# A change to a kernel

A Trainium2 kernel in raw Bass. Each change is traced through the code before it is run; then its result is given, and at the end why.

## The inputs

From the reference program:

~~~python
D_MODEL = 1024
BATCH = 1
SEQ = 256
DEPTH = 2
GRID_W = 64
RMS_EPS = 1e-6
NA_HEADS = 8
NA_HEAD_DIM = 64
NA_WIDTH = NA_HEADS * NA_HEAD_DIM
NA_KR = 8
NA_KC = 16
NA_QC = 16
NA_KCB = 2 * NA_QC
NA_NCB = GRID_W // NA_QC
FN_GROUPS = 8
FN_GROUP_DIM = 64
FN_WIDTH = FN_GROUPS * FN_GROUP_DIM
EVEN_IN = 3 * NA_WIDTH + FN_WIDTH
EVEN_MIX = NA_WIDTH + FN_WIDTH
ML_HEADS = 8
ML_QK_DIM = 64
ML_V_DIM = 128
ML_QK_WIDTH = ML_HEADS * ML_QK_DIM
ML_WIDTH = ML_HEADS * ML_V_DIM
ML_CHUNK = 64
ODD_IN = 2 * ML_QK_WIDTH + 2 * ML_WIDTH + 4 * ML_HEADS
MOE_GROUPS = 4
MOE_EXPERTS_PER_GROUP = 8
MOE_EXPERTS = MOE_GROUPS * MOE_EXPERTS_PER_GROUP
MOE_TOP_K = 2
MOE_FF = 512
MOE_BLOCK = 256
N_EVEN = (DEPTH + 1) // 2
N_ODD = DEPTH // 2
kernel_name = 'hybrid_natten_fnet_mlstm_hmoe_encoder'
_drawn_inputs = setup_inputs
def setup_inputs(seed: int = 0) -> dict:
    key = jax.random.key(seed)
    ks = jax.random.split(key, 21)
    nrm = lambda k, shape, scale: scale * jax.random.normal(k, shape, jnp.float32)
    gate_base = jnp.asarray([0.0, 3.0, 0.0, 3.0], jnp.float32)[None, :, None]
    od_gate_bias = (gate_base + nrm(ks[9], (N_ODD, 4, ML_HEADS), 0.1)).reshape(N_ODD, 4 * ML_HEADS)
    return {
        'x': nrm(ks[0], (BATCH, SEQ, D_MODEL), 1.0),
        'ev_norm': 1.0 + nrm(ks[1], (N_EVEN, D_MODEL), 0.05),
        'ev_w_in': nrm(ks[2], (N_EVEN, D_MODEL, EVEN_IN), D_MODEL ** -0.5),
        'ev_q_gain': 1.0 + nrm(ks[3], (N_EVEN, NA_HEAD_DIM), 0.05),
        'ev_k_gain': 1.0 + nrm(ks[4], (N_EVEN, NA_HEAD_DIM), 0.05),
        'ev_rel_bias': nrm(ks[5], (N_EVEN, NA_HEADS, 2 * NA_KR - 1, 2 * NA_KC - 1), 0.1),
        'ev_w_out': nrm(ks[6], (N_EVEN, EVEN_MIX, D_MODEL), EVEN_MIX ** -0.5),
        'od_norm': 1.0 + nrm(ks[7], (N_ODD, D_MODEL), 0.05),
        'od_w_in': nrm(ks[8], (N_ODD, D_MODEL, ODD_IN), D_MODEL ** -0.5),
        'od_gate_bias': od_gate_bias,
        'od_h_gain': 1.0 + nrm(ks[10], (N_ODD, ML_WIDTH), 0.05),
        'od_w_out': nrm(ks[11], (N_ODD, ML_WIDTH, D_MODEL), ML_WIDTH ** -0.5),
        'moe_norm': 1.0 + nrm(ks[12], (DEPTH, D_MODEL), 0.05),
        'moe_w_rg': nrm(ks[13], (DEPTH, D_MODEL, MOE_GROUPS), D_MODEL ** -0.5),
        'moe_b_rg': nrm(ks[14], (DEPTH, MOE_GROUPS), 0.01),
        'moe_w_re': nrm(ks[15], (DEPTH, D_MODEL, MOE_EXPERTS), D_MODEL ** -0.5),
        'moe_b_re': nrm(ks[16], (DEPTH, MOE_EXPERTS), 0.01),
        'moe_w_gate': nrm(ks[17], (DEPTH, MOE_EXPERTS, D_MODEL, MOE_FF), D_MODEL ** -0.5),
        'moe_w_up': nrm(ks[18], (DEPTH, MOE_EXPERTS, D_MODEL, MOE_FF), D_MODEL ** -0.5),
        'moe_w_down': nrm(ks[19], (DEPTH, MOE_EXPERTS, MOE_FF, D_MODEL), MOE_FF ** -0.5),
    }
def setup_inputs(seed=0):
    import zlib
    import numpy as np
    out = dict(_drawn_inputs(seed))
    spreads = {}
    factors = {}
    for name, (base, spread) in spreads.items():
        noise = np.random.default_rng([zlib.crc32(name.encode()), seed]).standard_normal(out[name].shape)
        drawn = base * np.exp(spread * noise) if base else spread * noise
        out[name] = jnp.asarray(drawn.astype(out[name].dtype))
    for name, factor in factors.items():
        out[name] = (out[name] * factor).astype(out[name].dtype)
    return out
~~~

## The kernel

This version passes the check below. Parts that the changes do not touch are left out, as marked.

~~~python
from contextlib import ExitStack
import numpy as np
import concourse.bass as bass
from concourse import mybir
P = 128
F32 = mybir.dt.float32
I32 = mybir.dt.int32
ALU = mybir.AluOpType
ACT = mybir.ActivationFunctionType
AX = mybir.AxisListType.X
ENG = mybir.EngineType
D = 1024
T = 256
TT = T // P
DC = D // P
EPS = 1e-6
GRID_W = 64
HEADS = 8
# ... lines 19 to 26 left out
GROUPS, PER_GROUP, FF = 4, 8, 512
EXPERTS = GROUPS * PER_GROUP
ROUTE = GROUPS + EXPERTS
CR = P // 2
QUAD = 4
QUADS = EXPERTS // QUAD
CAP = P // QUAD
MAX_ROUNDS = T // CAP
DN_ROWS = FF // P
COLS = D // QUAD
SLOTS = 11
SLOT = 4096
PIECES = 3 * EXPERTS
LOOP_AT = EXPERTS // 2
STATIC = EXPERTS - 1
APART = (0, STATIC - 1)
# ... lines 43 to 45 left out
C_IDENT = 0
C_TRI = C_IDENT + P
# ... lines 48 to 51 left out
C_COMMON = C_THR + MAX_ROUNDS
# ... lines 53 to 98 left out
def build(nc, a, out):
    ctx = ExitStack()
    with ctx:
        def sb(name, width, dt=F32):
            return ctx.enter_context(nc.sbuf_tensor(name, [P, width], dt))
        def sem(name):
            return ctx.enter_context(nc.semaphore(name))
        mem = sb("mem", SLOTS * SLOT + AREA)
        x = sb("x", TT * D)
# ... lines 108 to 110 left out
        cst = sb("cst", C_COMMON)
# ... lines 112 to 117 left out
        psum = ctx.enter_context(nc.psum_tensor("psum", [P, 8, 512], F32))
# ... lines 119 to 127 left out
        area = mem[:, SLOTS * SLOT:SLOTS * SLOT + AREA]
        x3 = x[:, :].rearrange("p (t d) -> p t d", t=TT)
        x_in = slot(6)[:, 0:TT * D].rearrange("p (t d) -> p t d", t=TT)
# ... lines 131 to 136 left out
        ident = cst[:, C_IDENT:C_TRI]
        tri = cst[:, C_TRI:C_ONES]
        ones = cst[:, C_ONES:C_SLOTID]
        slotid = cst[:, C_SLOTID:C_RANKW]
        rankw = cst[:, C_RANKW:C_THR]
        thr = cst[:, C_THR:C_COMMON]
# ... lines 143 to 148 stand in the diff
            return bank(p + 4 if n == 2 else p)
        n_a = 4 + 2
        n_c = 6 + 2
        ORDER_C = (0, 1, 4, 5, 2, 3)
        BANK_C = (4, 2, 4, 6, 4, 6)
        DENSE = {"A": (0, 1, 2, 3, 8, 9), "C": (8, 9, 10, 0, 1, 2, 7, 8)}
        RING = {"B": tuple(range(SLOTS)), "D": (0, 4, 1, 2, 3, 9, 6, 10, 5, 7, 8)}
        landed = [sem(f"landed_{n}") for n in range(SLOTS)]
        used = {ph: sem(f"used_{ph}") for ph in "ABCD"}
        total, arrived = [0] * SLOTS, {}
        for ph, n_loads in (("A", n_a), ("B", PIECES), ("C", n_c), ("D", PIECES)):
            for j in range(n_loads):
# ... lines 161 to 167 stand in the diff
        def piece_slot(ph, n):
            return slot(RING[ph][n % SLOTS])
        def place(e):
            return e if e < LOOP_AT else e + 1
        def dense_source(ph, j):
            w_in, w_out, order = ((a["ev_w_in"], a["ev_w_out"], range(4)) if ph == "A"
                                  else (a["od_w_in"], a["od_w_out"], ORDER_C))
            w, b = (w_in, order[j]) if j < len(order) else (w_out, j - len(order))
            rows = "(p c) n -> p c n" if ph == "C" and j < len(order) else "(c p) n -> p c n"
            return w[0, :, b * 512:(b + 1) * 512].rearrange(rows, p=P)
# ... lines 178 to 184 stand in the diff
        s_x = sem("x_ready")
        s_xd = sem("x_dealt")
        s_ssq = sem("squares_summed")
        s_ms = sem("mean_square_ready")
# ... lines 189 to 194 left out
        s_out = sem("out_stored")
# ... lines 196 to 225 left out
        both_layers = {n: sem(n) for n in
                       ("logits", "gsub", "gexp", "esub", "eexp", "rank", "count", "mask", "rounds", "sel", "gsel", "disp",
                        "xT_a", "xT_v", "silu", "hT", "gtp", "gtc", "y", "done", "final_a", "final_v")}
        ms = [{**moe_sems(l), **both_layers} for l in range(2)]
# ... lines 230 to 259 left out
        A = {**carve(area, [("bias", BIAS_ROWS * HEADS * GRID_W), ("st", 160), ("PT2", TT * T)]),
# ... lines 261 to 275 left out
        M = {**carve(area[:, 0:DC * T], [("xT", DC * P), ("GT", TT * P), ("y", COLS), ("sg", P), ("h", P),
# ... lines 277 to 323 left out
        xT_m = M["xT"].rearrange("p (c s) -> p c s", c=DC)
        hT_m = M["hT"].rearrange("p (k s) -> p k s", k=DN_ROWS)
        h_m = M["h"].rearrange("p (n k) -> p k n", k=DN_ROWS)
        rk3 = M["rank"].rearrange("p (t e) -> p t e", t=TT)
        G3 = M["G"].rearrange("p (t e) -> p t e", t=TT)
        def acc(g):
            return bank(g).rearrange("p (t n) -> p t n", t=TT), x3[:, :, g * COLS:(g + 1) * COLS]
        def x_by_rows(g):
            q = COLS // DC
            return x3.rearrange("p t (c q) -> p t q c", c=DC)[:, :, g * q:(g + 1) * q, :]
        def acc_and_x(l, g):
            if l == 1:
                return acc(g)
# ... lines 337 to 339 left out
        def _(sp):
            sp.dma_start(ident, a["c_common"][:, C_IDENT:C_TRI]).then_inc(s_load["ident"], 16)
            sp.dma_start(x_in[:, 0], a["x"][0, 0:P, :]).then_inc(s_load["x"], 16)
            for j in range(n_a):
                dst = dense_slot("A", j).rearrange("p (c n) -> p c n", c=DC)
                if j == 0:
                    src = dense_source("A", j)
                    for k in range(3):
                        sp.dma_start(dst[:, 2 * k:2 * k + 2], src[:, 2 * k:2 * k + 2]).then_inc(s_first[k], 16)
                    sp.dma_start(x_in[:, 1], a["x"][0, P:2 * P, :]).then_inc(s_load["x_low"], 16)
                    sp.dma_start(dst[:, 6:DC], src[:, 6:DC]).then_inc(arrived["A", 0][0], 16)
                    continue
                sp.dma_start(dst, dense_source("A", j)).then_inc(arrived["A", j][0], 16)
                if j == 3:
                    sp.dma_start(cst[:, C_TRI:C_COMMON], a["c_common"][:, C_TRI:C_COMMON]).then_inc(s_load["cst"], 16)
            def load(l, kind, e, to):
                name, rows = (("moe_w_gate", DC), ("moe_w_up", DC), ("moe_w_down", DN_ROWS))[kind]
                return sp.dma_start(to.rearrange("p (e f) -> p e f", e=1),
# ... lines 358 to 368 stand in the diff
                s = ms[l]
                n0 = 3 * LOOP_AT
                sp.wait_ge(used[ph], n0 + 3 - SLOTS)
                sp.wait_ge(s["rounds"], l + 1)
                extra = sp.value_load(extra_i[0:1, l:l + 1], min_val=0, max_val=EXPERTS * (MAX_ROUNDS - 1))
                with sp.Fori(0, extra + 1) as i:
                    e = sp.snap((i + STATIC) % EXPERTS)
                    sp.wait_ge(s["more_slots"], i + 1)
                    sp.sem_inc(s_free, 1)
                    for kind in range(3):
                        load(l, kind, e, piece_slot(ph, n0 + kind)).then_inc(s["more_landed"], 16)
            for n in range(PIECES):
# ... lines 381 to 384 left out
                if n < 4:
                    sp.wait_ge(used["A"], n + 1)
                elif n == 4:
                    sp.wait_ge(s_qms, 1)
                elif n == 5:
                    sp.wait_ge(s_sc, HP)
                    sp.wait_ge(s_f2, 2)
                elif n == 6:
# ... lines 393 to 395 left out
                elif n == 7:
                    sp.wait_ge(s_o, HP)
                elif n < 10:
# ... lines 399 to 405 stand in the diff
                if j < 6:
                    sp.wait_ge(used["B"], PIECES - SLOTS + 1 + j)
                elif j == 6:
                    sp.wait_ge(used["B"], PIECES)
                else:
                    sp.wait_ge(used["C"], 1)
                sp.dma_start(dense_slot("C", j).rearrange("p (c n) -> p c n", c=DC),
                             dense_source("C", j)).then_inc(arrived["C", j][0], 16)
            for n in range(PIECES):
                if n // 3 == LOOP_AT:
                    if n % 3 == 0:
                        last_and_more("D", 1)
                    continue
                if n == 0:
                    sp.wait_ge(used["C"], 4)
                elif n == 1:
                    sp.wait_ge(s_qTp["C"], 4)
                    sp.wait_ge(s_dl, HEADS)
                elif n < 4:
                    sp.wait_ge(used["C"], n + 3)
                elif n == 4:
                    sp.wait_ge(s_st, HEADS // 2)
                elif n == 5:
                    sp.wait_ge(s_nu, HEADS // 2)
                elif n == 6:
                    sp.wait_ge(s_nu, HEADS)
                    sp.wait_ge(s_hb, 2 * HEADS)
                elif n == 7:
                    sp.wait_ge(s_nu, HEADS)
                elif n == 8:
                    sp.wait_ge(s_hn, 2 * HEADS)
# ... lines 437 to 443 stand in the diff
                sp.wait_ge(ms[1]["final_v"], 2 * TT + g // 2 + 1)
                sp.dma_start(out[0].rearrange("(t p) d -> p t d", p=P)[:, :, g * COLS:(g + 1) * COLS],
                             acc(g)[1]).then_inc(s_out, 16)
            sp.wait_ge(s_out, 64)
        @block.gpsimd
        def _(pool):
            def bcast(row, n):
                return row.rearrange("(o n) -> o n", o=1).broadcast_to([P, n])
            pool.wait_ge(s_load["x"], 16)
            pool.wait_ge(s_load["x_low"], 16)
            for t in range(TT):
                pool.tensor_copy(x3[:, t].rearrange("p (c q) -> p c q", c=DC),
                                 x_in[:, t].rearrange("p (q c) -> p c q", c=DC)).then_inc(s_xd, 1)
            pool.wait_ge(*arrived["A", 3])
            for r in range(2):
                for k in range(BIAS_ROWS):
                    base = (k + 5 - r) * REL_C + (REL_C // 2 - (GRID_W - 1))
                    src = bass.AP(tensor=a["ev_rel_bias"].tensor, offset=base,
                                  ap=[[1, GRID_W], [REL_SIZE, HEADS], [1, GRID_W]])
                    pool.dma_start(bias_a[GRID_W * r:GRID_W * (r + 1), k], src).then_inc(s_load["bias"], 16)
# ... lines 464 to 492 left out
            pool.wait_ge(used["B"], PIECES)
            pool.dma_start(C["lcst"], a["c_layer1"]).then_inc(s_load["lc1"], 16)
        @block.scalar
        def _(act):
# ... lines 497 to 502 left out
            def norm(n):
                sq = SQ[n]
                for t in range(TT):
# ... lines 506 to 509 left out
                    nc.scalar.activation(sq[:, t * D:(t + 1) * D], (x3 if n else x_in)[:, t], ACT.Square,
                                         accum_out=small[:, 8 + t:9 + t]).then_inc(s_ssq, 1)
                if n % 2:
                    act.wait_ge(s_load["gmoe"], 32)
                    for p in (2, 3):
                        act.wait_ge(s_xTp, 4 * n + p + 1)
                        nc.scalar.copy(xnT_of(n)[:, 2 * p:2 * p + 2, :],
# ... lines 517 to 524 left out
            def moe(ph, l):
                s = ms[l]
# ... lines 527 to 531 left out
                def copy_chunks(q):
                    act.wait_ge(s["disp"], 2 * (QUADS * l + q) + 2)
                    for c in range(DC // 2):
                        nc.scalar.activation(xT_m[:, c], bank(6)[:, c * P:(c + 1) * P], ACT.Copy,
                                             scale=g_moe[l][:, c:c + 1]).then_inc(s["xT_a"], 1)
                def last_and_more():
                    act.wait_ge(s["rounds"], l + 1)
                    extra = act.value_load(extra_i[0:1, l:l + 1], min_val=0, max_val=EXPERTS * (MAX_ROUNDS - 1))
                    with act.Fori(0, extra + 1) as i:
                        act.wait_ge(s["more_pe"], i * 4 + 1)
                        for c in range(DC):
                            nc.scalar.activation(xT_m[:, c, 0:CAP], bank(6)[:, c * CAP:(c + 1) * CAP], ACT.Copy,
# ... lines 544 to 546 left out
                        nc.scalar.copy(M["GT"], bank(6)[:, 0:T]).then_inc(s["more_act"], 1)
                        act.wait_ge(s["more_pe"], i * 4 + 4)
                        nc.scalar.copy(M["y"], bank(5)[:, 0:COLS]).then_inc(s["more_act"], 1)
                for e in range(STATIC):
                    if e == LOOP_AT:
# ... lines 552 to 558 stand in the diff
                    if e % QUAD == QUAD - 1 and e + 1 != LOOP_AT:
                        copy_chunks((e + 1) // QUAD)
                    act.wait_ge(used[ph], 3 * place(e) + 3)
                    nc.scalar.copy(M["y"], bank(5)[:, 0:COLS]).then_inc(s["y"], 1)
                act.wait_ge(s["done"], l + 1)
                for part in range(TT if l == 0 else 1):
                    for g in (1, 3):
                        total_g, x_g = acc_and_x(l, g)
                        if l == 0:
                            total_g, x_g = total_g[:, part], x_g[:, part]
                        nc.scalar.copy(x_g, total_g).then_inc(s["final_a"], 1)
            norm(0)
            for k, name in enumerate(("ev_q_gain", "ev_k_gain")):
                for half in range(2):
                    act.dma_start(small[64 * half:64 * half + 64, k:k + 1],
                                  a[name].rearrange("o d -> d o")).then_inc(s_load["qkgain"], 16)
            for b in range(4):
                act.wait_ge(used["A"], b + 1)
# ... lines 577 to 593 left out
            def copy_f1(c):
                act.wait_ge(s_f1, c + 1)
                nc.scalar.copy(AB[:, c, 0:2 * HALF], mbank(6 + c % 2)[:, 0:2 * HALF]).then_inc(s_f1c, 1)
            def copy_probsT(h):
# ... lines 598 to 600 left out
                nc.scalar.copy(PT_a(h).rearrange("p (g j) -> p g j", j=GRID_W)[:, :, ::-1],
# ... lines 602 to 622 left out
            act.wait_ge(s_load["cst"], 16)
# ... lines 624 to 626 left out
            def copy_u(j):
                act.wait_ge(used["C"], j + 1)
                b = ORDER_C[j]
                src = mbank(BANK_C[j])
# ... lines 631 to 677 left out
            for h in range(HEADS):
# ... lines 679 to 686 left out
                    copy_hT(1)
                elif h > 3:
                    copy_hT(h - 2)
            h_roots(HEADS - 1)
            copy_hT(HEADS - 2)
            copy_hT(HEADS - 1)
            moe("D", 1)
            for g in (1, 3):
                act.wait_ge(ms[1]["final_a"], 2 * TT + g // 2 + 1)
                act.dma_start(out[0].rearrange("(t p) d -> p t d", p=P)[:, :, g * COLS:(g + 1) * COLS],
                              acc(g)[1]).then_inc(s_out, 16)
            act.wait_ge(s_out, 64)
        @block.vector
        def _(dve):
            V = nc.vector
            chain = [0]
            def join(n):
                chain[0] += n
                dve.wait_ge(dvc, chain[0])
# ... lines 706 to 708 left out
            def norm(n):
# ... lines 710 to 735 left out
                V.tensor_scalar(small[:, 10:12], small[:, 8:10], 1.0 / D, EPS, ALU.mult, ALU.add).then_inc(s_ms, 1)
# ... lines 737 to 744 left out
            def out_proj(ph):
                q = 512 // DC
                for nb in range(2):
                    for t in range(TT):
                        dve.wait_ge(s_proj[ph], 2 * nb + t + 1)
                        dst = x3[:, t].rearrange("p (c q) -> p c q", c=DC)[:, :, nb * q:(nb + 1) * q]
# ... lines 751 to 755 left out
            def moe(ph, l):
# ... lines 757 to 763 left out
                dve.wait_ge(s_load["cst"], 16)
# ... lines 765 to 819 left out
                def select(q):
                    for t in range(TT):
                        for k in range(QUAD):
                            e = QUAD * q + k
                            if e == STATIC:
                                continue
                            ins = V.tensor_scalar(Ss_m[:, t, k], slotid[:, 0:CAP], rk3[:, t, e:e + 1], inv_rms(t),
                                                  ALU.is_equal, ALU.mult)
                            if e in (QUAD * q + QUAD - 1, STATIC - 1):
                                ins.then_inc(s["sel"], 1)
                def select_gates(e):
                    for t in range(TT):
                        V.tensor_scalar(Gs_m[:, t], slotid[:, 0:CAP].unsqueeze(1).broadcast_to([P, QUAD, CAP]),
                                        rk3[:, t, e:e + 1], G3[:, t, e:e + 1], ALU.is_equal, ALU.mult).then_inc(s["gsel"], 1)
                def copy_chunks(q):
                    dve.wait_ge(s["disp"], 2 * (QUADS * l + q) + 1)
                    for c in range(DC // 2, DC):
                        V.tensor_scalar(xT_m[:, c], bank(7)[:, c % 4 * P:(c % 4 + 1) * P],
                                        g_moe[l][:, c:c + 1], None, ALU.mult).then_inc(s["xT_v"], 1)
                for t in range(TT):
                    link(V.tensor_tensor(Ss_m[:, t], slotid[:, 0:CAP].unsqueeze(1).broadcast_to([P, QUAD, CAP]),
                                         rk3[:, t, 0:QUAD].unsqueeze(2).broadcast_to([P, QUAD, CAP]), ALU.is_equal))
# ... lines 842 to 853 left out
                link(V.tensor_tensor(G3, w3[6], w3[7], ALU.add))
                select_gates(0)
                dve.wait_ge(s["count"], l + 1)
                link(V.reduce_max(st[:, 30:31], bank(5)[:, 64:96], AX))
# ... lines 858 to 865 stand in the diff
                    dve.wait_ge(s["rounds"], l + 1)
                    extra = dve.value_load(extra_i[0:1, l:l + 1], min_val=0, max_val=EXPERTS * (MAX_ROUNDS - 1))
                    with dve.Fori(0, extra + 1) as i:
                        e = dve.snap((i + STATIC) % EXPERTS)
                        first = dve.snap(((i + STATIC) // EXPERTS) * CAP)
                        dve.wait_ge(s["more_done"], i + 1)
                        for t in range(TT):
                            here = rk3[:, t, bass.ds(e, 1)].broadcast_to([P, CAP])
                            gate = G3[:, t, bass.ds(e, 1)].unsqueeze(2).broadcast_to([P, QUAD, CAP])
                            one = M["work"][:, t * CAP:(t + 1) * CAP]
                            V.tensor_tensor(one, here, slotid[:, bass.ds(first, CAP)], ALU.is_equal).then_inc(s["more_dve"], 1)
                            dve.wait_ge(s["more_dve"], i * 8 + (3 * t + 1))
                            V.tensor_scalar(Ss_m[:, t, 0], one, inv_rms(t), None, ALU.mult).then_inc(s["more_dve"], 1)
                            V.tensor_tensor(Gs_m[:, t], one.unsqueeze(1).broadcast_to([P, QUAD, CAP]), gate,
# ... lines 880 to 885 left out
                for e in range(STATIC):
                    q, k = divmod(e, QUAD)
                    if e == LOOP_AT:
                        last_and_more()
                        select(q)
# ... lines 891 to 897 stand in the diff
                    if k == 1 and q + 1 < QUADS and e + 3 != LOOP_AT:
                        select(q + 1)
                dve.wait_ge(s["done"], l + 1)
                for part in range(TT if l == 0 else 1):
                    for g in (0, 2):
                        total_g, x_g = acc_and_x(l, g)
                        if l == 0:
                            total_g, x_g = total_g[:, part], x_g[:, part]
                        V.tensor_copy(x_g, total_g).then_inc(s["final_v"], 1)
                if l == 0:
                    for part in range(TT):
                        dve.wait_ge(s["final_v"], 2 * (part + 1))
                        dve.wait_ge(s["final_a"], 2 * (part + 1))
                        dve.sem_inc(s_x, 1)
            V.memset(mixT_a[:, 0:2, :], 0.0).then_inc(s_warm, 1)
            dve.wait_ge(s_gr, 1)
            V.tensor_copy(g_cols[:, :], mbank(3)[:, 0:G_ROWS]).then_inc(s_gc, 1)
            dve.wait_ge(s_load["ident"], 16)
            V.tensor_tensor(fold_r, ident[:, 0:ROUTE], ident[:, CR:CR + ROUTE], ALU.add).then_inc(s_gc, 1)
# ... lines 917 to 919 left out
            for b in range(4):
                dve.wait_ge(used["A"], b + 1)
# ... lines 922 to 935 left out
                if b == 2:
                    for p in range(4):
                        dve.wait_ge(s_qTp["A"], p + 1)
                        dst = qkT_a[:, 2 * p:2 * p + 2, :].rearrange("p c (r j) -> p (c r) j", j=GRID_W)
                        src = mbank(p).rearrange("p (g j) -> p g j", j=GRID_W)
                        if p < 2:
                            V.tensor_scalar(dst[:, :, ::-1], src, small[:, 0:1], NA_DH ** -0.5,
                                            ALU.mult, ALU.mult).then_inc(s_qT["A"], 1)
                        else:
                            V.tensor_scalar(dst, src, small[:, 1:2], None, ALU.mult).then_inc(s_qT["A"], 1)
# ... lines 946 to 965 left out
            def copy_f2(c):
                dve.wait_ge(s_f2, c + 1)
                src = mbank(6 + c).rearrange("p (c t) -> p c t", c=2)
                dst = mixT_a[:, HP + 2 * c:HP + 2 * c + 2]
                V.tensor_copy(dst[:, :, 0:HALF], src[:, :, 0:HALF])
                V.tensor_copy(dst[:, :, HALF:T][:, :, ::-1], src[:, :, HALF:T]).then_inc(s_f2c, 1)
# ... lines 972 to 997 left out
            def copy_u(j):
                dve.wait_ge(used["C"], j + 1)
                b = ORDER_C[j]
                src = mbank(BANK_C[j] + 1)
# ... lines 1002 to 1125 left out
        def _(pe):
            def mm(out_, lhsT, rhs, start=True, stop=True):
                return nc.tensor.matmul(out_, lhsT, rhs, start=start, stop=stop)
# ... lines 1129 to 1143 left out
            def dense_block(ph, j, lhs, b0, chunk0=None, chunk_sem=s_xTv, midway=None):
                pe.wait_ge(*arrived[ph, j])
# ... lines 1146 to 1153 left out
                last.then_inc(used[ph], 1)
# ... lines 1155 to 1161 left out
            def first_block(b0):
                w = dense_slot("A", 0).rearrange("p (c n) -> p c n", c=DC)
                first_x_T(0)
                for t in range(TT):
                    for c in range(DC):
                        if t == 0:
                            pe.wait_ge(s_xTv, c + 1)
                            if c % 2 == 0:
                                pe.wait_ge(*((s_first[c // 2], 16) if c < 6 else arrived["A", 0]))
                        elif c % 4 == 0:
                            pe.wait_ge(s_xTv, DC + c // 4 + 1)
                        last = mm(bank(b0 + t), xnT_of(0)[:, c, t * P:(t + 1) * P], w[:, c, :], c == 0, c == DC - 1)
                        if t == 0 and c == 4:
                            first_x_T(1)
                last.then_inc(used["A"], 1)
            def moe(ph, l):
                s = ms[l]
# ... lines 1179 to 1181 left out
                for c in range(DC):
                    if c == DC // 2 or c == DC // 2 + 2:
                        pe.wait_ge(s_xTa, 2 * l + c // 2 - 1)
                    elif c % 2 == 0:
# ... lines 1186 to 1188 left out
                    last = mm(bank(6)[o:o + CR, 0:T], w, xnT_of(1)[:, c, :], c < 2, c >= DC - 2)
                last.then_inc(s_lp, 1)
                def x_to_sum(g):
                    return mm(bank(g).rearrange("p (t q c) -> p t q c", t=TT, c=DC), ident, x_by_rows(g))
                def half_to_sum(g, t):
                    return nc.tensor.matmul(bank(g)[:, t * COLS:(t + 1) * COLS].rearrange("p (q c) -> p q c", c=DC), ident,
                                            x_by_rows(g)[:, t], start=t == 0, stop=True, skip_group_check=True)
                pe.wait_ge(s_load["cst"], 16)
                mm(bank(7)[:, 0:2 * P], ident, cst[:, 0:2 * P])
                pe.wait_ge(s_lpc, l + 1)
                for t in range(TT):
                    last = mm(bank(4 + t)[:, 0:ROUTE], M["Ss"][:, t * P:(t + 1) * P], fold_r)
# ... lines 1201 to 1206 left out
                mm(rank[:, 0:32], tri, m3[:, 0])
                mm(rank[:, 32:64], ones, m3[:, 0], True, False)
                mm(rank[:, 32:64], tri, m3[:, 1], False, True).then_inc(s["rank"], 1)
                mm(count, ones, m3[:, 0], True, False)
                mm(count, ones, m3[:, 1], False, True).then_inc(s["count"], 1)
                half_to_sum(QUAD - 1, 0)
                def gather(out_, c, rhs):
                    for t in range(TT):
# ... lines 1215 to 1227 stand in the diff
                        if ready is not None:
                            ready(r)
                        for g in range(QUAD):
                            w = g_slot[:, r * FF + g * P:r * FF + (g + 1) * P]
                            both = bass.AP(tensor=w.tensor, offset=w.offset,
                                           ap=[list(w.ap[0]), [u_slot.offset - g_slot.offset, 2], [1, P]])
# ... lines 1234 to 1245 stand in the diff
                    return last
                def gates_T():
                    for t in range(TT):
                        last = nc.tensor.transpose(bank(6)[:, t * P:(t + 1) * P],
                                                   M["Gs"][:, t * P:(t + 1) * P], ident)
                    return last
                def combine(half_done=None):
                    for t in range(TT):
                        for g in range(QUAD):
                            last = nc.tensor.matmul(bank(g)[:, t * COLS:(t + 1) * COLS], M["GT"][g * CAP:(g + 1) * CAP, t * P:(t + 1) * P],
                                                    M["y"][g * CAP:(g + 1) * CAP, :], start=False, stop=True,
                                                    skip_group_check=True)
                        if t == 0 and half_done is not None:
                            last.then_inc(half_done, 1)
                    return last
                def gather_quad(q):
                    if q == 0:
                        for half in (1, 0):
                            for t in range(TT):
                                if half:
                                    pe.wait_ge(s["sel"], TT * QUADS * l + t + 1)
                                for c in range(4):
                                    last = nc.tensor.matmul(bank(6 + half)[:, c * P:(c + 1) * P],
                                                            x3[:, t, (4 * half + c) * P:(4 * half + c + 1) * P],
# ... lines 1270 to 1274 left out
                    for half in (1, 0):
                        if half == 0:
                            pe.wait_ge(s["gtc"], STATIC * l + QUAD * q)
# ... lines 1278 to 1281 left out
                def last_and_more():
                    g_slot, u_slot, d_slot = (piece_slot(ph, 3 * LOOP_AT + kind) for kind in range(3))
                    pe.wait_ge(s["rounds"], l + 1)
                    extra = pe.value_load(extra_i[0:1, l:l + 1], min_val=0, max_val=EXPERTS * (MAX_ROUNDS - 1))
                    with pe.Fori(0, extra + 1) as i:
                        pe.wait_ge(s["more_dve"], i * 8 + 6)
                        for c in range(DC):
                            last = gather(bank(6)[:, c * CAP:(c + 1) * CAP], c, [Ss_m[:, t, 0] for t in range(TT)])
# ... lines 1290 to 1295 left out
                        down(d_slot).then_inc(s["more_pe"], 1)
                        pe.wait_ge(s["more_act"], i * 11 + 11)
                        combine(s["more_slots"]).then_inc(s["more_done"], 1)
                for e in range(STATIC):
                    q, k = divmod(e, QUAD)
                    def chunk_ready(r):
                        pe.wait_ge(s["xT_v" if r >= DC // 2 else "xT_a"], (QUADS * l + q) * DC // 2 + r % 4 + 1)
                    n = 3 * place(e)
                    if e == LOOP_AT:
                        pe.wait_ge(s["y"], STATIC * l + e)
                        pe.wait_ge(s["gtc"], STATIC * l + e)
                        combine().then_inc(s["more_done"], 1)
                        last_and_more()
                    if e in (0, LOOP_AT):
# ... lines 1310 to 1316 stand in the diff
                                chunk_ready if k == 0 else None).then_inc(used[ph], 5 if e == LOOP_AT else 2)
                    if e not in (0, LOOP_AT):
                        pe.wait_ge(s["y"], STATIC * l + e)
                        pe.wait_ge(s["gtc"], STATIC * l + e)
                        combine()
                    pe.wait_ge(s["gsel"], TT * (STATIC * l + e + 1))
# ... lines 1323 to 1339 stand in the diff
                pe.wait_ge(s["y"], STATIC * (l + 1))
                pe.wait_ge(s["gtc"], STATIC * (l + 1))
                combine().then_inc(s["done"], 1)
            pe.wait_ge(s_warm, 1)
            for _ in range(2):
                mm(bank(6).rearrange("p (c t) -> p c t", c=2), mixT_a[:, 0, 0:P], mixT_a[:, 0:2, :])
            pe.wait_ge(s_load["ident"], 16)
            pe.wait_ge(s_load["gains"], 32)
            nc.tensor.transpose(mbank(3)[:, 0:G_ROWS], g_rows[0:G_ROWS, :], ident[0:G_ROWS, 0:G_ROWS]).then_inc(s_gr, 1)
            first_block(4)
# ... lines 1350 to 1358 left out
            def scores(hp):
                if hp >= 2:
                    pe.wait_ge(s_mx, 2 * hp - 2)
                for t in range(TT):
                    for h in (2 * hp, 2 * hp + 1):
                        r = slice(64 * (h % 2), 64 * (h % 2) + 64)
                        last = mm(mbank(h % 4)[:, t * T:(t + 1) * T], qkT_a[r, hp, t * P:(t + 1) * P],
                                  qkT_a[r, 4 + hp, :])
                last.then_inc(s_sc, 1)
            def seq_dft(c):
# ... lines 1369 to 1372 left out
                elif c >= 2:
                    pe.wait_ge(s_f1c, c - 1)
                for t in range(TT):
                    last = mm(mbank(6 + c % 2)[:, 0:2 * HALF], vf_a[:, t, 512 + c * P:512 + (c + 1) * P], seqdft[:, t, :], t == 0, t == 1)
                last.then_inc(s_f1, 1)
            def channel_dft(c):
# ... lines 1379 to 1382 left out
                mm(low, chdft[:, 0, :], AB[:, c, 0:HALF], True, False)
                mm(low, chdft[:, 1, :], AB[:, c, HALF:2 * HALF], False, True)
                mm(high, chdft[:, 0, :], AB[:, c, 1:HALF - 1], True, False)
                last = mm(high, chdft[:, 2, :], AB[:, c, HALF + 1:2 * HALF - 1], False, True)
                if c % 2:
                    last.then_inc(s_f2, 1)
            def times_v(hp):
# ... lines 1390 to 1394 left out
                for kt in range(TT):
                    for h in (2 * hp, 2 * hp + 1):
                        o = 64 * (h % 2)
                        last = mm(mbank(6)[o:o + 64, 0:T], vf_a[:, kt, 64 * h:64 * (h + 1)],
# ... lines 1399 to 1409 left out
            def out_rows(nb, t, chunks):
                if chunks[0] == HP:
                    pe.wait_ge(*arrived["A", 4 + nb])
# ... lines 1413 to 1490 left out
            def m_on_all(b):
                for g in range(4):
                    rows = slice(32 * g, 32 * g + HEADS)
                    last = mm(mbank(g), sel_c[rows, 4 * b + g, :], C["nM"][rows, :])
                last.then_inc(s_bc, 1)
            def part(j, b0, t, chunks):
# ... lines 1497 to 1505 left out
            pe.wait_ge(*arrived["C", 3])
# ... lines 1507 to 1509 left out
            part(3, 2, 1, range(DC)).then_inc(used["C"], 1)
# ... lines 1511 to 1525 left out
            def numerators(h):
# ... lines 1527 to 1544 left out
                mm(bb[:, VE:2 * VE], w[:, T + P:2 * T], v[1]).then_inc(s_nu, 1)
# ... lines 1546 to 1556 left out
            def project(h):
                if h == 0:
                    pe.wait_ge(*arrived["C", 6])
                    pe.wait_ge(*arrived["C", 7])
# ... lines 1561 to 1571 left out
            pe.wait_ge(*arrived["C", 5])
# ... lines 1573 to 1580 left out
            part(5, 2, 1, range(4, DC)).then_inc(used["C"], 1)
# ... lines 1582 to 1614 left out
~~~

## The check

Each version is built for the chip and then run in the instruction-level simulator with its race detector on. The run must end, and the outputs must be finite and agree with the reference within bounds. A version can fail by a data race, a semaphore race, a deadlock, NaN or inf, wrong values, a read of memory that it has not written, or a refusal by the build. The simulator fills memory that was never written with NaN and refuses most reads of bytes that still belong to an earlier tile. The race detector takes semaphore waits and drains, with what follows from them, as order. Queue order serves between TensorE's matmuls and transposes, except in the row-tile case below; on another engine it does not order a compute instruction's write after an earlier compute instruction's read, whatever the distance. It also counts as data races, when nothing orders them, two engines on one PSUM bank and 32-partition quadrant, reads included; two matmuls from different row tiles of one tiling mode into one bank and quadrant; and two Pool instructions in which different Q7 cores both read or both write the same 16 partitions, the cores being counted from each operand's start partition. A wait on an engine's compute instruction covers its earlier compute instructions. Most reads of SBUF or PSUM bytes last written under another tensor's name are refused, padding included.

## Change 1, to the kernel above

~~~diff
--- before.py
+++ after.py
@@ -143,6 +143,8 @@
         fold_r = small[:, 40:40 + ROUTE]
         def bank(b):
             return psum[:, b, :]
+        def up_bank(e):
+            return 7 if e == STATIC - 1 else 4
         def mbank(b):
             return psum[:, (b + 4) % 8, :]
         def xT_bank(n, p):
@@ -161,7 +163,7 @@
                 if ph in RING and j // 3 == LOOP_AT:
                     continue
                 n = DENSE[ph][j] if ph in DENSE else RING[ph][j % SLOTS]
-                total[n] += 16
+                total[n] += 32 if ph in RING and j == SLOTS else 16
                 arrived[ph, j] = (landed[n], total[n])
         def dense_slot(ph, j):
             return slot(DENSE[ph][j])
@@ -178,7 +180,9 @@
         s_load = {n: sem(f"loaded_{n}") for n in
                   ("x", "x_low", "ident", "cst", "lc0", "lc1", "bias", "qkgain", "gains", "gmoe", "route", "gates")}
         s_first = [sem(f"landed_A_first_part_{k}") for k in range(3)]
-        s_hd = sem("most_of_last_down_landed")
+        s_hd = sem("two_rows_of_last_down_landed")
+        s_h3 = sem("third_row_of_last_down_landed")
+        s_gh = {ph: sem(f"half_of_first_gate_used_{ph}") for ph in "BD"}
         s_warm = sem("warm_tile_ready")
         s_gr = sem("gains_in_psum")
         s_gc = sem("gains_copied")
@@ -358,11 +362,20 @@
                                     a[name][l, bass.ds(e, 1)].rearrange("e (p r) f -> p e (r f)", r=rows))
             def expert_piece(ph, l, n):
                 p, kind = divmod(n, 3)
+                if n == SLOTS:
+                    rows = a["moe_w_down"][l, p].rearrange("(p r) f -> p r f", r=DN_ROWS)
+                    to = piece_slot(ph, n).rearrange("p (r f) -> p r f", r=DN_ROWS)
+                    sp.wait_ge(s_gh[ph], 1)
+                    sp.dma_start(to[:, DN_ROWS // 2:], rows[:, DN_ROWS // 2:]).then_inc(arrived[ph, n][0], 16)
+                    sp.wait_ge(used[ph], 1)
+                    sp.dma_start(to[:, 0:DN_ROWS // 2], rows[:, 0:DN_ROWS // 2]).then_inc(arrived[ph, n][0], 16)
+                    return
                 if n == PIECES - 1:
                     rows = a["moe_w_down"][l, p - 1].rearrange("(p r) f -> p r f", r=DN_ROWS)
-                    to, most = piece_slot(ph, n).rearrange("p (r f) -> p r f", r=DN_ROWS), DN_ROWS - 1
-                    sp.dma_start(to[:, 0:most], rows[:, 0:most]).then_inc(s_hd, 16)
-                    sp.dma_start(to[:, most:DN_ROWS], rows[:, most:DN_ROWS]).then_inc(arrived[ph, n][0], 16)
+                    to = piece_slot(ph, n).rearrange("p (r f) -> p r f", r=DN_ROWS)
+                    sp.dma_start(to[:, 0:2], rows[:, 0:2]).then_inc(s_hd, 16)
+                    sp.dma_start(to[:, 2:3], rows[:, 2:3]).then_inc(s_h3, 16)
+                    sp.dma_start(to[:, 3:4], rows[:, 3:4]).then_inc(arrived[ph, n][0], 16)
                     return
                 load(l, kind, p if p < LOOP_AT else p - 1, piece_slot(ph, n)).then_inc(arrived[ph, n][0], 16)
             def last_and_more(ph, l):
@@ -399,7 +412,7 @@
                     sp.wait_ge(s_proj["A"], 2 if n == 8 else 4)
                 elif n == 10:
                     sp.wait_ge(s_proj["A"], 4)
-                else:
+                elif n > SLOTS:
                     sp.wait_ge(used["B"], n - SLOTS + 1)
                 expert_piece("B", 0, n)
             for j in range(n_c):
@@ -437,7 +450,7 @@
                     sp.wait_ge(s_hTp, HEADS)
                 elif n < 11:
                     sp.wait_ge(s_proj["C"], 2 if n == 9 else 4)
-                else:
+                elif n > SLOTS:
                     sp.wait_ge(used["D"], n - SLOTS + 1)
                 expert_piece("D", 1, n)
             for g in (0, 2):
@@ -552,7 +565,7 @@
                         last_and_more()
                     if e in (0, LOOP_AT):
                         copy_chunks(e // QUAD)
-                    act.wait_ge(used[ph], 3 * place(e) + 2)
+                    act.wait_ge(used[ph], 3 * place(e) + (1 if e == STATIC - 1 else 2))
                     nc.scalar.activation(M["sg"], bank(4)[:, 0:P], ACT.Silu).then_inc(s["silu"], 1)
                     act.wait_ge(s["gtp"], STATIC * l + e + 1)
                     nc.scalar.copy(M["GT"], bank(6)[:, 0:T]).then_inc(s["gtc"], 1)
@@ -858,8 +871,9 @@
                 link(V.tensor_tensor(st[:, 32:40], thr, st[:, 30:31].broadcast_to([P, MAX_ROUNDS]), ALU.is_lt))
                 link(V.reduce_sum(st[:, 31:32], st[:, 32:40], AX))
                 V.tensor_scalar(extra_i[:, l:l + 1], st[:, 31:32], float(EXPERTS), None, ALU.mult).then_inc(s["rounds"], 1)
-                def gated(src, silu, n, done):
+                def gated(src, silu, n, done, up):
                     dve.wait_ge(silu, n)
+                    dve.wait_ge(used[ph], up)
                     link(V.tensor_tensor(M["h"], src, M["sg"], ALU.mult))
                     V.transpose(hT_m, h_m).then_inc(done, 1)
                 def last_and_more():
@@ -891,7 +905,7 @@
                         select_gates(e)
                     if k == 0 and q:
                         copy_chunks(q)
-                    gated(bank(4)[:, P:2 * P], s["silu"], STATIC * l + e + 1, s["hT"])
+                    gated(bank(up_bank(e))[:, P:2 * P], s["silu"], STATIC * l + e + 1, s["hT"], 3 * place(e) + 2)
                     if e + 1 < STATIC and e + 1 != LOOP_AT:
                         dve.wait_ge(s["gtp"], STATIC * l + e + 1)
                         select_gates(e + 1)
@@ -1215,13 +1229,15 @@
                         last = mm(out_, x3[:, t, c * P:(c + 1) * P], rhs[t], t == 0, t == TT - 1)
                     return last
                 ORDER_R = (*range(DC // 2, DC), *range(DC // 2))
-                def one_half(j, w_slot, k, ready=None):
+                def one_half(j, w_slot, k, ready=None, half_done=None, b_=4):
                     for r in ORDER_R:
                         if ready is not None:
                             ready(r)
                         for g in range(QUAD):
-                            last = mm(bank(4)[g * CAP:(g + 1) * CAP, j * P:(j + 1) * P], xT_m[:, r, k * CAP:(k + 1) * CAP],
+                            last = mm(bank(b_)[g * CAP:(g + 1) * CAP, j * P:(j + 1) * P], xT_m[:, r, k * CAP:(k + 1) * CAP],
                                       w_slot[:, r * FF + g * P:r * FF + (g + 1) * P], r == ORDER_R[0], r == ORDER_R[-1])
+                        if half_done is not None and r == DC - 1:
+                            last.then_inc(half_done, 1)
                     return last
                 def gate_up(g_slot, u_slot, k, ready=None):
                     for r in ORDER_R:
@@ -1234,12 +1250,10 @@
                             last = mm(bank(4)[g * CAP:(g + 1) * CAP, 0:2 * P].rearrange("p (j n) -> p j n", j=2),
                                       xT_m[:, r, k * CAP:(k + 1) * CAP], both, r == ORDER_R[0], r == ORDER_R[-1])
                     return last
-                def keep_going():
-                    mm(bank(7), ident, cst[:, 0:512])
-                def down(d_slot, waits=()):
+                def down(d_slot, landed_by_row=None):
                     for r in range(DN_ROWS):
-                        if waits and r in (0, DN_ROWS - 1):
-                            pe.wait_ge(*waits[r // (DN_ROWS - 1)])
+                        if landed_by_row is not None and r in landed_by_row:
+                            pe.wait_ge(*landed_by_row[r])
                         for g in range(QUAD):
                             last = mm(bank(5)[g * CAP:(g + 1) * CAP, 0:COLS], hT_m[:, r, :],
                                       d_slot[:, r * D + g * COLS:r * D + (g + 1) * COLS], r == 0, r == DN_ROWS - 1)
@@ -1310,7 +1324,8 @@
                         gather_quad(q)
                     pe.wait_ge(*arrived[ph, n])
                     if e in APART:
-                        one_half(0, piece_slot(ph, n), k, chunk_ready if k == 0 else None).then_inc(used[ph], 1)
+                        one_half(0, piece_slot(ph, n), k, chunk_ready if k == 0 else None,
+                                 s_gh[ph] if e == 0 else None).then_inc(used[ph], 1)
                     else:
                         pe.wait_ge(*arrived[ph, n + 1])
                         gate_up(piece_slot(ph, n), piece_slot(ph, n + 1), k,
@@ -1323,17 +1338,16 @@
                     gates_T().then_inc(s["gtp"], 1)
                     if e in APART:
                         pe.wait_ge(*arrived[ph, n + 1])
-                        one_half(1, piece_slot(ph, n + 1), k).then_inc(used[ph], 1)
+                        one_half(1, piece_slot(ph, n + 1), k, b_=up_bank(e)).then_inc(used[ph], 1)
                     if e == 0:
                         x_to_sum(QUAD - 2)
                         half_to_sum(QUAD - 1, 1).then_inc(s["more_slots"], 1)
-                    if e == STATIC - 1:
-                        keep_going()
                     if k == QUAD - 1 and e + 1 != LOOP_AT:
                         gather_quad(q + 1)
                     pe.wait_ge(s["hT"], STATIC * l + e + 1)
                     if e == STATIC - 1:
-                        down(piece_slot(ph, n + 2), ((s_hd, 16 * (l + 1)), arrived[ph, n + 2])).then_inc(used[ph], 1)
+                        down(piece_slot(ph, n + 2), {0: (s_hd, 16 * (l + 1)), 2: (s_h3, 16 * (l + 1)),
+                                                     3: arrived[ph, n + 2]}).then_inc(used[ph], 1)
                     else:
                         pe.wait_ge(*arrived[ph, n + 2])
                         down(piece_slot(ph, n + 2)).then_inc(used[ph], 1)
~~~

### Trace

1. Hunks in order.
 - `up_bank(e)`: 7 for e = 30, otherwise 4.
 - `total[n] += 32` for piece 11 in phases B and D.
 - Semaphores: `s_hd` relabelled, `s_h3` new, `s_gh` one per phase.
 - SP: piece 11 (down weights of expert 3) goes in two halves; piece 95 goes in three parts.
 - SP loops: the `else` becomes `elif n > SLOTS` in B and D.
 - ACT: the Silu wait at e = 30 drops from `+ 2` to `+ 1`.
 - DVE: `gated` gains `up` and a wait on `used[ph]`; its source bank is `up_bank(e)`.
 - PE: `one_half` gains `half_done` and `b_`; `keep_going` goes; `down` takes a dictionary of waits by row.

2. Piece 11, bytes. `divmod(11, 3)` gives p = 3, kind = 2. Its slot is `RING[ph][0]`, slot 0 in both phases, which holds piece 0, the gate weights of e = 0. The gate read is `w_slot[:, r * FF + g * P:...]`, so r = 4..7 reads columns 2048..4095 and r = 0..3 reads 0..2047. Down rows are 1024 wide, so `to[:, 2:]` is 2048..4095 and `to[:, 0:2]` is 0..2047. `ORDER_R` is 4, 5, 6, 7, 0, 1, 2, 3, and `half_done` fires on the last matmul of r = 7. Is every reader of the upper half finished by then? The sixteen matmuls of r = 4..7 are issued before or as that one, and the Trainium skill's TensorE page says matmuls start and complete in program order. `sp.wait_ge(s_gh[ph], 1)` therefore covers them. The lower half waits `used[ph]` >= 1, incremented by the last matmul of r = 3. These are two distinct instructions, so neither increment displaces the other.

3. Piece 11, layout and source. The old path was `"e (p r) f -> p e (r f)"` with r = 4; the new one is `"(p r) f -> p r f"` with r = 4 for source, and `"p (r f) -> p r f"` for the slot. Partition p receives rows 4p..4p+3 both ways. Expert index 3 is below `LOOP_AT` = 16, so no shift applies.

4. Piece 11, counts. Each half adds 16 to `landed[0]`, and `total` adds 32. Could one half plus part of the other meet the wait? The threshold is the full total, which needs all 16 increments of each. The next piece on slot 0 is 22, which SP issues after `used[ph]` >= 12; place 3 ends at used = 12, after `pe.wait_ge(*arrived[ph, n + 2])` at e = 3. The earlier wait on `arrived[ph, 0]` is ahead of the gate matmuls, hence ahead of `s_gh`. Piece 11 is not skipped, as 11 // 3 is 3. In phase C slot 0 is taken at j = 3 with `total` already including the 32, so later thresholds agree.

5. SP chains. In B, n = 10 waits `s_proj["A"]`; n = 11 falls through with no wait there, and `expert_piece` holds both; n = 12 waits used >= 2 as before. In D, n = 9 and 10 take `elif n < 11`, and n = 11 likewise falls through. Could SP block for ever on `s_gh`? The gate of e = 0 needs piece 0 and `chunk_ready`, all issued or produced without piece 11; then `used` reaches 1 from the same run of matmuls. Each `s_gh` semaphore serves one phase, so threshold 1 is right in both layers.

6. Piece 95. It lies in slot position 95 % 11 = 7, after SP waits used >= 85. Parts are rows 0..1, 2, 3, on `s_hd`, `s_h3` and `landed`. `down` waits 16 (l+1) on `s_hd` at r = 0, the same on `s_h3` at r = 2, `arrived` at r = 3; row 1 is covered by r = 0. `total` adds 16 for j = 95, matching the single DMA that increments `landed`. Other experts pass no dictionary and keep `pe.wait_ge(*arrived[ph, n + 2])`.

7. Used counts at the end. `place(30)` = 31, n = 93. After e = 29 used is 93; gate makes 94, up 95, down 96. The jump at e = 16 is consistent: 48 + 5 = 53 = 51 + 2.

8. Silu at e = 30 now waits 94. It reads `bank(4)[:, 0:P]` while PE goes on to the up matmuls. Do they share a bank? `b_=up_bank(e)` sends them to bank 7, so bank 4 has no writer; `gates_T` writes bank 6 and `down` bank 5. At e = 0 both halves remain in bank 4 and Silu still waits used >= 2, after the up half. Middle trip e = 10 (n = 30): `gate_up` adds 2, Silu waits 32, unchanged.

9. Silu writes `M["sg"]`, now possibly sooner. Has DVE finished reading it for e = 29? PE waits `s["hT"]` for e = 29 before `down`, and only later issues the gate of e = 30. That `hT` increment is on the transpose after the linked multiply, so the read is over before used reaches 94.

10. Bank 7 at e = 30. Who touched it last? `gather_quad(7)`, issued at e = 27, filled it, and DVE's `copy_chunks(7)` at e = 28 drains it. For e = 28, k = 0, PE's `chunk_ready` waits for `xT_v` at r = 4..7, up to `(QUADS*l+7)*4 + 4`, all four DVE copies. The up matmuls come two experts later, so no read remains. e = 30 has k = 2, so no further `gather_quad` follows. Columns P..2P on all four quadrants are written for g = 0..3, first with `start` at r = 4, so stale bits and data do not enter.

11. DVE at e = 30 reads `bank(7)[:, P:2 * P]`. Silu alone would no longer prove the up half done. `dve.wait_ge(used[ph], up)` with up = 95 closes it. One PSUM input with `M["sg"]` in SBUF is a legal VectorE form. Its `hT` write also follows used 93, hence the previous `down` read. PE reaches any later bank 7 write only after `s["hT"]`.

12. `gated` now requires five arguments. Does the dynamic loop in DVE's `last_and_more` call it with four? Those lines are partly left out. The printed counts speak against it: `more_dve` rises 8 per trip, six from the two t passes, leaving two; a call to `gated` would add only one on `done`, and its `link` advances a Python-side chain count that a runtime loop would outrun. The one printed call passes five.

13. Removing `keep_going`: it held no wait or increment, and no printed line reads its result. No other use of the name is printed. The sum of semaphores grows by three; moe-specific ones are partly unseen, so the total cannot be formed.

14. Weighing. No step ended in a fault. The riskiest new access is DVE's read of bank 7 at e = 30, now decoupled from Silu; `dve.wait_ge(used[ph], up)` orders it. Next is the early overwrite of slot 0, ordered by `s_gh` and `ORDER_R`. The residue is the unseen loop lines and the semaphore total. The forecast is a pass.

Verdict before the run: it passes the check (chance of passing: 89 in 100).

### Result

The version passed the check. It also gave the right result on a Trainium2 chip.

## Why change 1 passed

A near version failed with a data race:

~~~text
PsumBankConflict: PSUM bank conflict (core 0): Activation READ(psum) and the earlier PE WRITE(psum) both use PSUM bank 4, partitions 0-31, and nothing orders them: the earlier instruction is PE instruction #313 and engine Activation is only synchronized with PE instructions through #302.
Prior Instruction I-3334 :  PE Matmult out=[dt.float32@psum_set+2176:[[4096, 32], [1, 128]]] in=[dt.float32@mem_set+7168:[[49184, 128], [1, 128]], dt.float32@mem_set+45824:[[49184, 128], [1, 32]]] start_tensor_calc=False stop_tensor_calc=False tile_size=(128, 32) tile_position=(0, 0) 
[cut]
~~~

From that version to this one (the hunks that bear on the fault; 6 others are left out):

~~~diff
--- before.py
+++ after.py
@@ -144,4 +144,6 @@
         def bank(b):
             return psum[:, b, :]
+        def up_bank(e):
+            return 7 if e == STATIC - 1 else 4
         def mbank(b):
             return psum[:, (b + 4) % 8, :]
@@ -566,5 +566,5 @@
                     if e in (0, LOOP_AT):
                         copy_chunks(e // QUAD)
-                    act.wait_ge(used[ph], 3 * place(e) + (1 if e in APART else 2))
+                    act.wait_ge(used[ph], 3 * place(e) + (1 if e == STATIC - 1 else 2))
                     nc.scalar.activation(M["sg"], bank(4)[:, 0:P], ACT.Silu).then_inc(s["silu"], 1)
                     act.wait_ge(s["gtp"], STATIC * l + e + 1)
@@ -903,5 +906,5 @@
                     if k == 0 and q:
                         copy_chunks(q)
-                    gated(bank(4)[:, P:2 * P], s["silu"], STATIC * l + e + 1, s["hT"], 3 * place(e) + 2)
+                    gated(bank(up_bank(e))[:, P:2 * P], s["silu"], STATIC * l + e + 1, s["hT"], 3 * place(e) + 2)
                     if e + 1 < STATIC and e + 1 != LOOP_AT:
                         dve.wait_ge(s["gtp"], STATIC * l + e + 1)
@@ -1225,10 +1230,10 @@
                     return last
                 ORDER_R = (*range(DC // 2, DC), *range(DC // 2))
-                def one_half(j, w_slot, k, ready=None, half_done=None):
+                def one_half(j, w_slot, k, ready=None, half_done=None, b_=4):
                     for r in ORDER_R:
                         if ready is not None:
                             ready(r)
                         for g in range(QUAD):
-                            last = mm(bank(4)[g * CAP:(g + 1) * CAP, j * P:(j + 1) * P], xT_m[:, r, k * CAP:(k + 1) * CAP],
+                            last = mm(bank(b_)[g * CAP:(g + 1) * CAP, j * P:(j + 1) * P], xT_m[:, r, k * CAP:(k + 1) * CAP],
                                       w_slot[:, r * FF + g * P:r * FF + (g + 1) * P], r == ORDER_R[0], r == ORDER_R[-1])
                         if half_done is not None and r == DC - 1:
@@ -1336,10 +1339,8 @@
                     if e in APART:
                         pe.wait_ge(*arrived[ph, n + 1])
-                        one_half(1, piece_slot(ph, n + 1), k).then_inc(used[ph], 1)
+                        one_half(1, piece_slot(ph, n + 1), k, b_=up_bank(e)).then_inc(used[ph], 1)
                     if e == 0:
                         x_to_sum(QUAD - 2)
                         half_to_sum(QUAD - 1, 1).then_inc(s["more_slots"], 1)
-                    if e == STATIC - 1:
-                        keep_going()
                     if k == QUAD - 1 and e + 1 != LOOP_AT:
                         gather_quad(q + 1)
~~~

The weakest place is the ACT read of `bank(4)[:, 0:P]` by Silu while PE writes the up half of the same expert. The PSUM page gives the rule: two engines on one bank × 32-partition quadrant collide even at disjoint columns, so separate column ranges protect nothing.

The near version let Silu pass after the gate half for both members of `APART`, with the up half still in bank 4. Its message shows this at e = 0 of layer 0. The write at psum+2176 is bank 4 (2048) plus 128, the up columns. The weights at mem+7168 are slot 1 plus 3072, so r = 6, g = 0. PE #313 is 11 past #302, which fits two transposes, eight matmuls of r = 4 and 5, and this one.

Here `(1 if e == STATIC - 1 else 2)` makes e = 0 wait for used 2, after the whole up half. Only e = 30 reads early, and there `b_=up_bank(e)` sends the up half to bank 7. DVE reads that bank after `dve.wait_ge(used[ph], up)` with 95. The earlier readers of bank 7 finished by e = 28, through `chunk_ready`.

The trace in hindsight. The forecast was right. Step 8 decided it: it names bank 4 as shared at e = 0, keeps Silu at used >= 2, and gives e = 30 a separate bank. Steps 10 and 11 close bank 7's earlier and later accesses. Step 12 rested on left-out lines, including the definition of `link`, and step 13 on an unseen semaphore total. The pass settles both: the kernel builds, runs, and has enough semaphores.

To carry over. When an engine's read of one half of a PSUM bank is released before TensorE has written the other half, check for each affected iteration that the two halves lie in different banks or quadrants, that the wait still covers both, or that TensorE waits for the read before it writes the other half; disjoint columns of one bank and quadrant are not enough.
